# A change to a kernel

A Trainium2 kernel in Tile for eight cores. Each change is traced through the code before it is run; then its result is given, and at the end why.

## The inputs

From the reference program:

~~~python
D_MODEL = 1024
BATCH = 1
SEQ = 256
DEPTH = 2
CTX_LEN = 256
GRID_W = 64
N_HEADS = 8
QK_NOPE_DIM = 128
QK_ROPE_DIM = 64
V_HEAD_DIM = 128
Q_LORA_RANK = 256
KV_LORA_RANK = 256
ROPE_BASE = 10000.0
Q_BLOCK = 128
MLA_SCALE = (QK_NOPE_DIM + QK_ROPE_DIM) ** -0.5
MLA_WIDTH = N_HEADS * V_HEAD_DIM
S5_WIDTH = 1024
S5_GROUP = 16
S5_GROUPS = S5_WIDTH // S5_GROUP
S5_STATE = 64
DT_MIN = 1e-3
DT_MAX = 1e-1
D_FF = 2816
FFN_RESIDUAL_WEIGHT = 0.5
N_ADA = 9
EPS = 1e-6
IN_SPLITS = (Q_LORA_RANK, KV_LORA_RANK, QK_ROPE_DIM, S5_WIDTH, D_MODEL)
IN_COLS = Q_LORA_RANK + KV_LORA_RANK + QK_ROPE_DIM + S5_WIDTH + 2 * D_MODEL
kernel_name = "hybrid_mla_s5_macaron_dit"
~~~

The reference program's inputs, by name, type and shape, before any split over the cores:

~~~text
x: bfloat16 [1, 256, 1024]
c: bfloat16 [1, 1024]
ctx: bfloat16 [1, 256, 1024]
c_ctx: bfloat16 [1024]
ada_w: bfloat16 [2, 1024, 9216]
ada_b: bfloat16 [2, 9216]
norm_pre: bfloat16 [2, 3, 1024]
norm_post: bfloat16 [2, 3, 1024]
ffn_w_gate: bfloat16 [2, 2, 1024, 2816]
ffn_w_up: bfloat16 [2, 2, 1024, 2816]
ffn_w_down: bfloat16 [2, 2, 2816, 1024]
w_in: bfloat16 [2, 1024, 3648]
q_norm: bfloat16 [2, 256]
w_uq: bfloat16 [2, 256, 1536]
kv_norm: bfloat16 [2, 256]
w_ukv: bfloat16 [2, 256, 2048]
w_o_mla: bfloat16 [2, 1024, 1024]
s5_a_re: bfloat16 [2, 2, 64, 64]
s5_a_im: bfloat16 [2, 2, 64, 64]
s5_log_dt: bfloat16 [2, 2, 64]
s5_b_re: bfloat16 [2, 2, 64, 64, 16]
s5_b_im: bfloat16 [2, 2, 64, 64, 16]
s5_c_re: bfloat16 [2, 2, 64, 16, 64]
s5_c_im: bfloat16 [2, 2, 64, 16, 64]
s5_d: bfloat16 [2, 1024]
glu_w: bfloat16 [2, 1024, 1024]
glu_b: bfloat16 [2, 1024]
w_o_s5: bfloat16 [2, 1024, 1024]
w_out: bfloat16 [2, 1024, 1024]
~~~

## The kernel

This version passes the check below. Parts that the changes do not touch are left out, as marked.

~~~python
import math
import ml_dtypes
import numpy as np
import concourse.bass as bass
import concourse.tile as tile
from concourse import mybir
BF = mybir.dt.bfloat16
F32 = mybir.dt.float32
F16 = mybir.dt.float16
I32 = mybir.dt.int32
AF = mybir.ActivationFunctionType
OP = mybir.AluOpType
AX = mybir.AxisListType
PSUM = bass.MemoryType.PSUM
GROUPS = [list(range(8))]
ALL = ("core_a", "core_b", "hbm")
P = 128
DEPTH = 2
EPS = 1e-6
MLA_SCALE = (128 + 64) ** -0.5
TWO_PI_HI = 6.28125
TWO_PI_LO = 2 * math.pi - 6.28125
T = 32
N = 256
# ... lines 25 to 47 left out
def _tables():
# ... lines 49 to 52 left out
    ang = np.concatenate([ar, ar, ac, ac], axis=-1)
# ... lines 54 to 58 left out
    ident = np.eye(128)
    cmask = (p[:, None] // 64 == (p[None, :] // 16) % 2).astype(np.float64)
    bmask = (p[:, None] // 32 == p[None, :] // 32).astype(np.float64)
    return ident, qt, kc, ks, cmask, bmask
def kernel(tc: tile.TileContext, ins: dict, outs: list) -> None:
    nc = tc.nc
    out = outs[0]
    V, S, G, PE, SY = nc.vector, nc.scalar, nc.gpsimd, nc.tensor, nc.sync
    ident_np, qt_np, kc_np, ks_np, cmask_np, bmask_np = _tables()
    bf = ml_dtypes.bfloat16
    import contextlib
    es = contextlib.ExitStack()
    with es:
        cp = es.enter_context(tc.tile_pool(name="cst", bufs=1))
        wp = es.enter_context(tc.tile_pool(name="wts", bufs=1))
        fp = es.enter_context(tc.tile_pool(name="ffw", bufs=2))
        xp = es.enter_context(tc.tile_pool(name="xch", bufs=1))
        ap_ = es.enter_context(tc.tile_pool(name="act", bufs=1))
        s5p = es.enter_context(tc.tile_pool(name="s5w", bufs=1))
        pp = es.enter_context(tc.tile_pool(name="ps", bufs=6, space=PSUM))
        ps_ = es.enter_context(tc.tile_pool(name="pst", bufs=2, space=PSUM))
        def const(name, arr):
            h = nc.inline_tensor(np.ascontiguousarray(arr), name=name)
            return h
        def mm_ps(name):
# ... lines 84 to 114 stand in the diff
            LQ.append((key, dst, src, us))
        def pop(after=None):
            key, dst, src, us = LQ.pop(0)
            if dst is None:
                src()
                return 0.0
            ins_ = SY.dma_start(out=dst, in_=src)
            if after is not None:
                tc.add_manual_dep(ins_.ins, after.ins.name, LDEP, reason="load behind a send")
            return us
# ... lines 125 to 131 left out
        def load_ada(l, sub):
            if l == 0 and sub:
                t = adapair[:, :, 384 * (sub - 1):384 * sub]
            else:
                t = wp.tile([P, 8, 384], BF, name="adaw", tag="adaw")
            v = ins["ada_w"][l].rearrange("(k p) c -> p k c", p=P)
            for h in range(2):
                push(("ada", l, sub), t[:, 4 * h:4 * h + 4], v[:, 4 * h:4 * h + 4, bass.ds(pid * 384 + 3072 * sub, 384)], 1.2)
            return t
        def load_ffn(l, f):
# ... lines 142 to 155 left out
        def load_mixer(l):
# ... lines 157 to 171 left out
            src = w["lat"][:, :, 512:576]
# ... lines 173 to 186 left out
        def load_mixer2(l):
            w = mixw[l]
            key2 = ("mix2", l)
            for nm, src_ in (("omla", "w_o_mla"), ("glu", "glu_w"), ("os5", "w_o_s5")):
                w[nm] = wp.tile([P, 8, 128], BF, name="w" + nm, tag="w" + nm)
                v = ins[src_][l].rearrange("(k p) c -> p k c", p=P)
                for h in range(2):
                    push(key2, w[nm][:, 4 * h:4 * h + 4], v[:, 4 * h:4 * h + 4], 0.75)
            w["out"] = wp.tile([P, 8, 1024], BF, name="wout", tag="wout")
            v = ins["w_out"][l].rearrange("(k p) c -> p k c", p=P)
            for k in range(8):
                push(key2, w["out"][:, k], v[:, k], 0.8)
# ... lines 199 to 244 stand in the diff
                n = cc.remote_dma_broadcast_einops(dst, src, remote_sem=recv, **pat)
# ... lines 246 to 258 stand in the diff
            mv = mps[:, 0:6].rearrange("p (i v) -> p i v", v=2)
            for i in range(3):
# ... lines 261 to 279 stand in the diff
            r0 = ap_.tile([P, 2 * T], F32, name="nwr", tag="nwr" + tg)
            a, b, r0 = a[:, 0:w], b[:, 0:w], r0[:, 0:w]
            V.tensor_scalar(r0.bitcast(I32), m.bitcast(I32), -0.5, 1597463007.0, OP.mult, OP.add)
# ... lines 283 to 286 left out
        def rstd_of(sq, nk, scale, tg):
            st = sm_ps("st")
# ... lines 289 to 295 left out
        def bk(t):
            return t.unsqueeze(2).to_broadcast([P, 8, T])
# ... lines 298 to 304 stand in the diff
            V.tensor_tensor(xa[:], X[s][:], bk(A[:]), OP.mult)
            rt = rstd_of(sq, 8, 1.0 / 1024, s)
            V.tensor_tensor(xa[:], xa[:], bt(rt[:]), OP.mult)
            h = xp.tile([P, 8, T], F16, name="hs", tag="hs" + s)
# ... lines 309 to 315 stand in the diff
            yg = ap_.tile([P, 8, T], F32, name="yg", tag="yg" + s)
            V.tensor_tensor(yg[:], y, bk(Gt[:]), OP.mult)
            rt = rstd_of(sq, 8, scale / 1024, s)
            V.tensor_tensor(yg[:], yg[:], bt(rt[:]), OP.mult)
            xn = ap_.tile([P, 8, T], F32, name=f"X{s}", tag=f"X{s}", bufs=2)
            V.tensor_tensor(xn[:], X[s][:], yg[:], OP.add)
            X[s] = xn
        def gather_h(h, s):
# ... lines 324 to 329 stand in the diff
            hr = gather_h(h, s)
            yield
            need(("ffn", l, f))
            wg, wu, wd = ffw[l, f]
            act = ap_.tile([P, 3, N], BF, name="act", tag="act" + s)
            for m in range(3):
                mw = 128 if m < 2 else 96
                gu = mm_ps("gu")
                for i, wt in enumerate((wg, wu)):
                    for k in range(8):
                        PE.matmul(gu[0:mw, 256 * i:256 * i + 256], wt[:, k, 128 * m:128 * m + mw], hr[:, :, k, :],
                                  start=(k == 0), stop=(k == 7))
# ... lines 342 to 347 stand in the diff
                for j in range(2):
                    dm = 2 * m2 + j
                    for k in range(3):
                        kw = 128 if k < 2 else 96
                        PE.matmul(dps[:, 256 * j:256 * j + 256], wd[0:kw, k, 128 * dm:128 * dm + 128], act[0:kw, k],
# ... lines 353 to 358 stand in the diff
                    V.tensor_copy(dst[:, 0], src[:, 0])
                    S.copy(dst[:, 1], src[:, 1])
            rcv = xp.tile([P, 8, 8 * T], BF, name="rcv", tag="rcv" + s)
            exchange(rcv[:], snd[:].rearrange("p s m t -> p s (m t)"), "s" + s, rearrange="R p S f -> S p R f")
            yield
# ... lines 364 to 367 left out
        mixw = {}
        s5w = {}
        E = V
        def s5_load(l):
            b = s5p.tile([P, 2, 8, 16], BF, name="s5b", tag=f"s5b{l}")
            c = s5p.tile([P, 2, 2, 64], BF, name="s5c", tag=f"s5c{l}")
            for i, nm in enumerate(("re", "im")):
                S.dma_start(out=b[:, i], in_=ins["s5_b_" + nm][l].rearrange("d (q g) n c -> (g n) (d q) c", g=2))
                S.dma_start(out=c[:, i], in_=ins["s5_c_" + nm][l].rearrange("d g c n -> (g c) d n"))
# ... lines 377 to 410 stand in the diff
            rt = s5p.tile([P, 9, 16], F32, name="s5rt", tag="s5q3")
            tb = taus[:, 0:9].unsqueeze(2).to_broadcast([P, 9, 16])
            V.tensor_tensor(rt[:], r.unsqueeze(1).to_broadcast([P, 9, 16]), tb, OP.mult)
# ... lines 414 to 444 stand in the diff
                br, bi = s5raw[l][0][:, 0], s5raw[l][0][:, 1]
                frb = fr[:, 8 * l:8 * l + 8].unsqueeze(2).to_broadcast([P, 8, 16])
                fib = fi[:, 8 * l:8 * l + 8].unsqueeze(2).to_broadcast([P, 8, 16])
                o = slice(8 * l, 8 * l + 8)
# ... lines 449 to 534 stand in the diff
                    for i in range(2):
# ... lines 536 to 547 stand in the diff
        qrow = cp.tile([P, 1], F32, name="qrow")
        qtab_h = const("qtab", qt_np.astype(bf))
        ktab_h = const("ktab", np.stack([kc_np, ks_np], 1).astype(bf))
        qtab = cp.tile([P, N], BF, name="qtab")
        ktab = cp.tile([P, 2, T], BF, name="ktab")
        def late_consts():
            SY.dma_start(out=qmask[:], in_=qm_h[:])
            SY.dma_start(out=qrow[:], in_=qrow_h[:])
            SY.dma_start(out=qtab[:], in_=qtab_h[:])
            SY.dma_start(out=ktab[:], in_=ktab_h[:][:, :, bass.ds(pid * T, T)])
        def mixer(l):
            last = l == DEPTH - 1
            w = mixw[l]
            segs = ("c", "x")
            osegs = (1,) if last else (0, 1)
            s0 = osegs[0]
            hr, lat, gate, kq, zr, z2s, orc, zzr, att, yrc, wops = ({} for _ in range(11))
            sh = {}
            st = {}
            u = ap_.tile([P, 2, N], BF, name="u", tag="u", bufs=1)
            um = s5p.tile([P, 4, 2, N], BF, name="um", tag="s5PT")
            kn = ap_.tile([P, 2, N], F16, name="kn", tag="kn", bufs=1)
            vv = ap_.tile([P, 4, P], BF, name="vv", tag="vv", bufs=1)
            def enter(s):
                h = sublayer_in(l, s, 1)
                hr[s] = gather_h(h, s)
                sh[s] = h
            def latents(s):
# ... lines 576 to 580 left out
                nr = 6 if s == "x" else 5
# ... lines 582 to 602 left out
                if s == "x":
# ... lines 604 to 607 left out
                    V.tensor_tensor(ls[:, 4], k1[:], k2[:], OP.add)
# ... lines 609 to 611 left out
                exchange(lr[:], ls[:], "l" + s, repeat="R p k t -> S p k R t")
                lat[s] = lr[:].rearrange("p k r t -> p k (r t)")
            def inputs(s):
                si = segs.index(s)
                ups = mm_ps("ups")
                for k in range(8):
                    PE.matmul(ups[:, 0:N], w["ugg"][:, 0, k], hr[s][:, :, k, :], start=(k == 0), stop=(k == 7))
                S.copy(u[:, si], ups[:, 0:N])
                for q in range(4):
                    V.tensor_scalar(um[:, q, si], u[:, si], qmask[:, q:q + 1], None, OP.mult)
            def gates(s):
                gps = mm_ps("gps")
                for i in range(2):
                    for k in range(8):
                        PE.matmul(gps[:, N * i:N * i + N], w["ugg"][:, 1 + i, k], hr[s][:, :, k, :], start=(k == 0), stop=(k == 7))
                gt = ap_.tile([P, 2, N], BF, name="gt", tag="gt" + s, bufs=1)
                S.activation(gt[:].rearrange("p a n -> p (a n)"), gps[:], AF.Tanh, scale=0.5)
                gate[s] = gt
            def states():
                sw = s5w[l]
                Win, rot, rho = sw["Win"], sw["rot"], sw["rho"]
                bps = [mm_ps("bre"), mm_ps("bim")]
                for i in range(2):
# ... lines 635 to 656 left out
                x1 = s5p.tile([P, 512], F32, name="x1", tag="s5e1")
# ... lines 658 to 663 left out
                so = [s5p.tile([P, 8, 64], BF, name="sor", tag="sor"), s5p.tile([P, 8, 64], BF, name="soi", tag="soi")]
# ... lines 665 to 678 left out
            def intra():
                Kb = s5w[l]["Kb"]
# ... lines 681 to 691 left out
            def readout():
                CA = s5w[l]["CA"]
# ... lines 694 to 721 left out
            def keys(s):
                si = segs.index(s)
                kps = mm_ps("knp")
                for k in range(2):
                    PE.matmul(kps[:, 0:N], w["ukv"][:, k, 0:128], lat[s][:, 2 + k], start=(k == 0), stop=(k == 1))
                for c2 in range(2):
                    for k in range(2):
                        PE.matmul(kps[:, N + 128 * c2:N + 128 * c2 + 128], lat[s][:, 2 + k, 128 * c2:128 * c2 + 128], w["ukv"][:, k, 128:256],
                                  start=(k == 0), stop=(k == 1))
                S.copy(kn[:, si], kps[:, 0:N])
                V.tensor_copy(vv[:, 2 * si:2 * si + 2].rearrange("p c d -> p (c d)"), kps[:, N:2 * N])
            def queries(s):
# ... lines 734 to 744 left out
            def scores(s):
                nk = 2 if s == "c" else 4
# ... lines 747 to 764 left out
            def attend(s):
                nk = 2 if s == "c" else 4
                pT = ap_.tile([P, 4, N], BF, name="pT", tag="pT", bufs=1)
                for qc, (pe, dg) in enumerate(att[s]):
                    tp = mm_ps("ptp")
                    for c in range(nk):
                        PE.matmul(tp[:, 128 * c:128 * c + 128], pe[:, 128 * c:128 * c + 128], dg[:], start=True, stop=True)
                    dst = pT[:, 0:nk, 128 * qc:128 * qc + 128]
                    src = tp[:, 0:128 * nk].rearrange("p (c q) -> p c q", c=nk)
                    if qc == 0:
# ... lines 775 to 780 stand in the diff
                osn = xp.tile([P, N], BF, name="osn", tag="osn" + s)
                S.copy(osn[:], ops_[:, 0:N])
                ort = xp.tile([P, 8, N], BF, name="or", tag="snd" + s)
                exchange(ort[:], osn[:], "l" + s, repeat="R p n -> S p R n")
                orc[s] = ort
# ... lines 786 to 792 stand in the diff
                gth = ap_.tile([P, N], F32, name="gth", tag="gth")
                S.activation(gth[:], gps[:, 0:N], AF.Tanh, bias=gb[:, 0:1], scale=0.25)
                zz = xp.tile([P, N], BF, name="zz", tag="zz" + s)
                V.scalar_tensor_tensor(zz[:], gth[:], 1.0, z2s[s][:], OP.add, OP.mult)
# ... lines 797 to 817 left out
            def leave(s):
                wps = sm_ps("wops")
                for mo in range(8):
                    for r in range(8):
                        PE.matmul(wps[:, T * mo:T * mo + T], w["out"][:, r, 128 * mo:128 * mo + 128], yrc[s][:, r], start=(r == 0), stop=(r == 7))
                sublayer_out(l, s, 1, wps[:, 0:256], 0.25)
            import types
            return types.SimpleNamespace(**{k: v for k, v in locals().items() if callable(v)})
# ... lines 826 to 869 stand in the diff
                m.attend("c")
            m.readout()
# ... lines 872 to 879 stand in the diff
            if not last:
                m.mla_out("c")
# ... lines 882 to 921 stand in the diff
        for k in range(8):
            PE.transpose(ot[:, 128 * k:128 * k + 128], xb[:, k], ident)
        os_ = xp.tile([T, 1024], BF, name="os", tag="os")
        V.tensor_copy(os_[:], ot[:])
        of = xp.tile([P, 8, 256], BF, name="of", tag="hrc")
# ... lines 927 to 929 left out
~~~

## The check

Each version is built for the chip and then run in the instruction-level simulator with its race detector on. The run must end, and the outputs must be finite and agree with the reference within bounds. A version can fail by a data race, a semaphore race, a deadlock, NaN or inf, wrong values, a read of memory that it has not written, or a refusal by the build. The simulator fills memory that was never written with NaN and refuses most reads of bytes that still belong to an earlier tile. Tile gives a tile its slot at its first write; tiles of one tag take their slots in the order in which the code first writes them, while other ready work may be reordered; a deadlock over slots is found when the kernel is built.

## Change 1, to the kernel above

~~~diff
--- before.py
+++ after.py
@@ -84,31 +84,34 @@
             return pp.tile([P, 512], F32, name=name, tag="mm")
         def sm_ps(name):
             return ps_.tile([P, 512], F32, name=name, tag="sm")
-        cbf_h = const("cbf", np.concatenate([ident_np, np.ones((128, 128)), cmask_np, bmask_np], 1).astype(bf))
+        cbf_h = const("cbf", np.concatenate([ident_np, np.ones((128, 128))], 1).astype(bf))
         pid = SY.partition_id()
-        rows2 = cp.tile([64, P], BF, name="rows2")
-        V.memset(rows2[:], 0.0)
-        rows1 = cp.tile([P, P], BF, name="rows1")
-        V.memset(rows1[:], 0.0)
-        S.dma_start(out=rows2[0:8, :], in_=ins["c"].rearrange("o (k p) -> (o k) p", p=P))
-        S.dma_start(out=rows2[8:16, :], in_=ins["c_ctx"].rearrange("(k p) -> k p", p=P))
-        cbf = cp.tile([P, 512], BF, name="cbf")
+        rowsA = cp.tile([P, P], BF, name="rowsA")
+        rowsB = cp.tile([P, P], BF, name="rowsB")
+        rowsC = cp.tile([16, P], BF, name="rowsC")
+        rowsD = cp.tile([36, P], BF, name="rowsD")
+        V.memset(rowsA[:], 0.0)
+        S.dma_start(out=rowsC[0:8, :], in_=ins["c"].rearrange("o (k p) -> (o k) p", p=P))
+        S.dma_start(out=rowsC[8:16, :], in_=ins["c_ctx"].rearrange("(k p) -> k p", p=P))
+        cbf = cp.tile([P, 256], BF, name="cbf")
         S.dma_start(out=cbf[:], in_=cbf_h[:])
         ident, ones = cbf[:, 0:128], cbf[:, 128:256]
-        cmask, bmask = cbf[:, 256:384], cbf[:, 384:512]
-        S.dma_start(out=rows1[0:48, :], in_=ins["norm_pre"].rearrange("l s (k p) -> (l s k) p", p=P))
-        S.dma_start(out=rows1[48:96, :], in_=ins["norm_post"].rearrange("l s (k p) -> (l s k) p", p=P))
         xin = xp.tile([2 * T, 1024], BF, name="xin", tag="os")
         S.dma_start(out=xin[0:T, :], in_=ins["ctx"][0])
         S.dma_start(out=xin[T:2 * T, :], in_=ins["x"][0])
-        S.dma_start(out=rows2[16:32, :], in_=ins["s5_a_re"].rearrange("l d (q g) n -> (l d q) (g n)", g=2))
-        S.dma_start(out=rows2[32:48, :], in_=ins["s5_a_im"].rearrange("l d (q g) n -> (l d q) (g n)", g=2))
+        adb = ins["ada_b"].rearrange("l (i p) -> l i p", p=P)
+        S.dma_start(out=rowsA[48:120, :], in_=adb[0])
+        S.dma_start(out=rowsA[0:48, :], in_=ins["norm_pre"].rearrange("l s (k p) -> (l s k) p", p=P))
+        S.dma_start(out=rowsD[0:16, :], in_=ins["s5_a_re"].rearrange("l d (q g) n -> (l d q) (g n)", g=2))
+        S.dma_start(out=rowsD[16:32, :], in_=ins["s5_a_im"].rearrange("l d (q g) n -> (l d q) (g n)", g=2))
         ldt = cp.tile([16, 2], BF, name="ldt")
         S.dma_start(out=ldt[:], in_=ins["s5_log_dt"].rearrange("l d (q g) -> (l d q) g", g=2))
-        S.dma_start(out=rows1[114:118, :], in_=ins["q_norm"].rearrange("l (i p) -> (l i) p", p=P))
-        S.dma_start(out=rows1[118:122, :], in_=ins["kv_norm"].rearrange("l (i p) -> (l i) p", p=P))
-        S.dma_start(out=rows1[122:124, :], in_=ins["glu_b"][:])
-        S.dma_start(out=rows1[124:126, :], in_=ins["s5_d"][:])
+        S.dma_start(out=rowsD[32:34, :], in_=ins["glu_b"][:])
+        S.dma_start(out=rowsD[34:36, :], in_=ins["s5_d"][:])
+        S.dma_start(out=rowsB[0:72, :], in_=adb[1])
+        S.dma_start(out=rowsB[72:120, :], in_=ins["norm_post"].rearrange("l s (k p) -> (l s k) p", p=P))
+        S.dma_start(out=rowsB[120:124, :], in_=ins["q_norm"].rearrange("l (i p) -> (l i) p", p=P))
+        S.dma_start(out=rowsB[124:128, :], in_=ins["kv_norm"].rearrange("l (i p) -> (l i) p", p=P))
         LQ = []
         LDEP = mybir.DependencyInfo(mybir.DependencyClass.Sync, mybir.DependencyReason.DATA)
         def push(key, dst, src, us):
@@ -199,46 +202,23 @@
         adaw = {}
         adaw[0, 0] = load_ada(0, 0)
         need(("ada", 0, 0))
-        ab = ins["ada_b"].rearrange("l (s q p) -> l s q p", s=3, p=P)
-        for l in range(DEPTH):
-            for sub in range(3):
-                o = 96 + 9 * l + 3 * sub
-                SY.dma_start(out=rows1[o:o + 3, :], in_=ab[l, sub, bass.ds(pid * 3, 3)])
         ffw = {}
         ffw[0, 0] = load_ffn(0, 0)
         need(("ffn", 0, 0))
-        colp = cp.tile([P, P], F32, name="colp")
-        tps = ps_.tile([P, P], BF, name="tps", tag="sm")
-        PE.transpose(tps[:], rows1[:], ident)
-        V.tensor_copy(colp[:], tps[:])
-        gains = cp.tile([P, 104], F32, name="gains")
-        V.tensor_scalar(gains[:, 0:96], colp[:, 0:96], 0.375, None, OP.mult)
-        V.tensor_scalar(gains[:, 96:104], colp[:, 114:122], 0.375, None, OP.mult)
-        npre8 = gains[:, 0:48].rearrange("p (l s k) -> p l s k", l=2, s=3)
-        npost8 = gains[:, 48:96].rearrange("p (l s k) -> p l s k", l=2, s=3)
-        adab = colp[:, 96:114].rearrange("p (l i) -> p l i", l=2)
-        qng = gains[:, 96:100].rearrange("p (l i) -> p l i", l=2)
-        kvng = gains[:, 100:104].rearrange("p (l i) -> p l i", l=2)
-        glub = colp[:, 122:124]
-        s5d = colp[:, 124:126]
-        col2 = cp.tile([P, 64], F32, name="col2")
-        tps2 = ps_.tile([P, 64], BF, name="tps2", tag="sm")
-        PE.transpose(tps2[:], rows2[:], ident[0:64, 0:64])
-        V.tensor_copy(col2[:], tps2[:])
-        ldt2 = cp.tile([16, 2, 64], BF, name="ldt2")
-        V.tensor_copy(ldt2[:], ldt[:].unsqueeze(2).to_broadcast([16, 2, 64]))
-        ldtT = cp.tile([P, 16], F32, name="ldtT")
-        tps3 = ps_.tile([P, 16], BF, name="tps3", tag="sm")
-        PE.transpose(tps3[:], ldt2[:].rearrange("p g n -> p (g n)"), ident[0:16, 0:16])
-        V.tensor_copy(ldtT[:], tps3[:])
+        def turned(src, n, name):
+            t = cp.tile([P, n], F32, name=name)
+            ps = ps_.tile([P, P], BF, name="tps", tag="sm")
+            PE.transpose(ps[:, 0:n], src, ident[0:n, 0:n])
+            V.tensor_copy(t[:], ps[:, 0:n])
+            return t
         X = {}
         for s in ("c", "x"):
             X[s] = ap_.tile([P, 8, T], F32, name=f"X{s}", tag=f"X{s}", bufs=2)
-        xps = ps_.tile([P, 8, 2 * T], BF, name="xps", tag="sm")
-        for k in range(8):
-            PE.transpose(xps[:, k], xin[:, 128 * k:128 * k + 128], ident[0:64, 0:64])
-        V.tensor_copy(X["c"][:], xps[:, :, 0:T])
-        V.tensor_copy(X["x"][:], xps[:, :, T:2 * T])
+        gains = cp.tile([P, 104], F32, name="gains")
+        npre8 = gains[:, 0:48].rearrange("p (l s k) -> p l s k", l=2, s=3)
+        npost8 = gains[:, 48:96].rearrange("p (l s k) -> p l s k", l=2, s=3)
+        qng = gains[:, 96:100].rearrange("p (l i) -> p l i", l=2)
+        kvng = gains[:, 100:104].rearrange("p (l i) -> p l i", l=2)
         def exchange(dst, src, stream, quota=1.2, **pat):
             with tc.collective(replica_groups=GROUPS, shared_outs=[dst], sems=1, stream=stream) as cc:
                 (recv,) = cc.sems
@@ -246,13 +226,9 @@
                 trig = cc.last_trigger
                 cc.wait_inc(recv, n, acquire=[dst])
             release(quota, trig)
-        silt = cp.tile([P, 16], F32, name="silt")
-        S.activation(silt[:], col2[:, 0:16], AF.Tanh, scale=0.5)
-        silc = cp.tile([P, 8, 2], BF, name="silc")
-        V.scalar_tensor_tensor(silc[:].rearrange("p k v -> p v k"), silt[:].rearrange("p (v k) -> p v k", v=2), 1.0,
-                               col2[:, 0:16].rearrange("p (v k) -> p v k", v=2), OP.add, OP.mult)
         mods = {}
-        def modulation(l, sub):
+        adab = {}
+        def mod_send(l, sub):
             need(("ada", l, sub))
             w = adaw[l, sub]
             mps = sm_ps("mps")
@@ -261,19 +237,29 @@
                 for k in range(8):
                     PE.matmul(mv[:, i], w[:, k, 128 * i:128 * i + 128], silc[:, k], start=(k == 0), stop=(k == 7))
             msend = ap_.tile([P, 3, 2], F32, name="msend", tag="msend")
-            V.scalar_tensor_tensor(msend[:], mv, 0.5, adab[:, l, 3 * sub:3 * sub + 3].unsqueeze(2).to_broadcast([P, 3, 2]), OP.mult, OP.add)
+            V.tensor_scalar(msend[:], mv, 0.5, None, OP.mult)
             mrecv = cp.tile([P, 24, 2], F32, name=f"mrecv{l}{sub}")
             exchange(mrecv[:].rearrange("p (r i) v -> p r (i v)", r=8), msend[:].rearrange("p i v -> p (i v)"), "mod",
                      repeat="R p f -> S p R f")
+            return mrecv
+        def mod_use(l, sub, mrecv, which=("c", "x")):
+            bias = adab[l][:, 24 * sub:24 * sub + 24]
             mt = mrecv[:].rearrange("p (m k) v -> p m k v", m=3)
-            for vi, s in enumerate(("x", "c")):
+            for s in which:
                 if l == 1 and s == "c" and sub == 2:
                     continue
+                vi = ("x", "c").index(s)
+                md = cp.tile([P, 24], F32, name=f"M{l}{s}{sub}")
+                V.tensor_tensor(md[:], mrecv[:, :, vi], bias, OP.add)
                 A = cp.tile([P, 8], F32, name=f"A{l}{s}{sub}")
-                V.scalar_tensor_tensor(A[:], mt[:, 1, :, vi], 1.0, npre8[:, l, sub], OP.add, OP.mult)
-                Gt = cp.tile([P, 8], F32, name=f"G{l}{s}{sub}")
-                V.scalar_tensor_tensor(Gt[:], mt[:, 2, :, vi], 0.5, npost8[:, l, sub], OP.mult, OP.mult)
-                mods[l, s, sub] = (A, mt[:, 0, :, vi], Gt)
+                V.scalar_tensor_tensor(A[:], md[:, 8:16], 1.0, npre8[:, l, sub], OP.add, OP.mult)
+                mods[l, s, sub] = [A, md[:, 0:8], md[:, 16:24], None]
+        def gate_gain(l, s, sub):
+            md = mods[l, s, sub]
+            if md[3] is None:
+                md[3] = cp.tile([P, 8], F32, name=f"G{l}{s}{sub}")
+                V.scalar_tensor_tensor(md[3][:], md[2], 0.5, npost8[:, l, sub], OP.mult, OP.mult)
+            return md[3]
         def newton(rt, m, w, tg):
             a = ap_.tile([P, 2 * T], F32, name="nwa", tag="nwa" + tg)
             b = ap_.tile([P, 2 * T], F32, name="nwb", tag="nwb" + tg)
@@ -298,7 +284,7 @@
         def bt(t):
             return t.unsqueeze(1).to_broadcast([P, 8, T])
         def sublayer_in(l, s, sub):
-            A, B, _ = mods[l, s, sub]
+            A, B = mods[l, s, sub][0:2]
             sq = ap_.tile([P, 8, T], BF, name="sq", tag="sq" + s)
             S.activation(sq[:], X[s][:], AF.Square)
             xa = ap_.tile([P, 8, T], F32, name="xa", tag="xa" + s)
@@ -309,7 +295,7 @@
             V.tensor_tensor(h[:], xa[:], bk(B), OP.add)
             return h
         def sublayer_out(l, s, sub, yps, scale):
-            _, _, Gt = mods[l, s, sub]
+            Gt = gate_gain(l, s, sub)
             y = yps.rearrange("p (k t) -> p k t", k=8)
             sq = ap_.tile([P, 8, T], BF, name="sq", tag="sq" + s)
             S.activation(sq[:], y, AF.Square)
@@ -324,6 +310,17 @@
             hr = xp.tile([P, 8, 8, T], F16, name="hr", tag="hr" + s)
             exchange(hr[:], h[:], "s" + s, repeat="R p k t -> S p R k t")
             return hr
+        FQ = []
+        def fill(us):
+            while FQ and us > 0:
+                c = next(FQ[0], None)
+                if c is None:
+                    FQ.pop(0)
+                else:
+                    us -= c
+        def drain_fill():
+            fill(1e9)
+        late = {}
         def ffn(l, f, s):
             sub = 0 if f == 0 else 2
             h = sublayer_in(l, s, sub)
@@ -342,6 +339,7 @@
                 sg = ap_.tile([P, N], BF, name="sg", tag="sg", bufs=2)
                 S.activation(sg[0:mw], gu[0:mw, 0:256], AF.Silu)
                 V.tensor_tensor(act[0:mw, m], sg[0:mw], gu[0:mw, 256:512], OP.mult)
+                fill(1.3)
             snd = xp.tile([P, 8, 8, T], BF, name="snd", tag="snd" + s)
             for m2 in range(4):
                 dps = mm_ps("dps")
@@ -353,6 +351,7 @@
                                   start=(k == 0), stop=(k == 2))
                 dst = snd[:, :, 2 * m2:2 * m2 + 2, :].rearrange("p s m t -> p m s t")
                 src = dps[:].rearrange("p (m s t) -> p m s t", m=2, s=8)
+                fill(0.3)
                 if m2 < 3:
                     (V.tensor_copy if m2 == 1 else S.copy)(dst, src)
                 else:
@@ -377,34 +376,51 @@
             return b, c
         CA = s5p.tile([P, 2, 2, 9, 4, 2, 16], BF, name="s5CA")
         Bm = s5p.tile([P, 2, 2, 4, 2, 16], BF, name="s5Bm")
+        Kb = s5p.tile([P, 2, 8, P], BF, name="s5Kb")
         G.memset(CA[:], 0.0)
         G.memset(Bm[:], 0.0)
+        G.memset(Kb[:], 0.0)
         taus = s5p.tile([P, 64], F32, name="taus")
         G.iota(taus[:], pattern=[[1, 64]], base=0, channel_multiplier=0, allow_small_or_imprecise_dtypes=True)
-        def sincos(dst_s, dst_c, ang, w, half=None):
-            reduce_angle(ang, w)
+        def reduce_angle(ang, w):
+            ki = s5p.tile([P, 512], I32, name="ki", tag="s5q4")
+            kf = s5p.tile([P, 512], F32, name="kf", tag="s5q5")
+            c = 0.1 + w / 1900
+            V.tensor_scalar(ki[:, 0:w], ang, 1.0 / (2 * math.pi), None, OP.mult)
+            yield c
+            V.tensor_copy(kf[:, 0:w], ki[:, 0:w])
+            yield c
+            V.scalar_tensor_tensor(ang, kf[:, 0:w], -TWO_PI_HI, ang, OP.mult, OP.add)
+            yield 2 * c
+            V.scalar_tensor_tensor(ang, kf[:, 0:w], -TWO_PI_LO, ang, OP.mult, OP.add)
+            yield 2 * c
+            V.tensor_scalar(ang, ang, 3.1415925, -3.1415925, OP.min, OP.max)
+            yield c
+        def sincos(dst_s, dst_c, ang, w):
+            yield from reduce_angle(ang, w)
             S.activation(dst_s, ang, AF.Sin)
             a2 = s5p.tile([P, 512], F32, name="ang2", tag="s5q3")
             V.tensor_scalar(a2[:, 0:w], ang, math.pi / 2, None, OP.add)
-            reduce_angle(a2[:, 0:w], w)
+            yield 0.1 + w / 1900
+            yield from reduce_angle(a2[:, 0:w], w)
             S.activation(dst_c, a2[:, 0:w], AF.Sin)
-        def reduce_angle(ang, w):
-            ki = s5p.tile([P, 512], I32, name="ki", tag="s5q4")
-            kf = s5p.tile([P, 512], F32, name="kf", tag="s5q5")
-            V.tensor_scalar(ki[:, 0:w], ang, 1.0 / (2 * math.pi), None, OP.mult)
-            V.tensor_copy(kf[:, 0:w], ki[:, 0:w])
-            V.scalar_tensor_tensor(ang, kf[:, 0:w], -TWO_PI_HI, ang, OP.mult, OP.add)
-            V.scalar_tensor_tensor(ang, kf[:, 0:w], -TWO_PI_LO, ang, OP.mult, OP.add)
-            V.tensor_scalar(ang, ang, 3.1415925, -3.1415925, OP.min, OP.max)
         f72 = lambda t: t.rearrange("p a b -> p (a b)")
-        sm = s5p.tile([P, 20, 16], F32, name="s5sm")
+        sm = s5p.tile([P, 16, 16], F32, name="s5sm")
         pw = s5p.tile([P, 2, 9, 16], F32, name="s5pw")
+        pwb = s5p.tile([P, 2, 9, 16], BF, name="s5pwb")
         mag = s5p.tile([P, 9, 16], F32, name="s5mag")
         at = s5p.tile([P, 9, 16], F32, name="s5at")
-        Bd = s5p.tile([P, 2, 16, 16], F32, name="s5B")
-        def s5_early():
-            are, aim = col2[:, 16:32], col2[:, 32:48]
-            (dt, r, th, t1, t2, t3, em1, er, s2, sn, nr, ni, den, fr, fi, ang) = [sm[:, i] for i in range(16)]
+        Bd = s5p.tile([P, 2, 16, 16], BF, name="s5B")
+        ldtT = s5p.tile([P, 16], F32, name="ldtT")
+        def s5_first():
+            late["D"] = turned(rowsD[:], 36, "colD")
+            are, aim = late["D"][:, 0:16], late["D"][:, 16:32]
+            ldt2 = s5p.tile([16, 2, 64], BF, name="ldt2", tag="s5q3")
+            V.tensor_copy(ldt2[:], ldt[:].unsqueeze(2).to_broadcast([16, 2, 64]))
+            tps3 = ps_.tile([P, 16], BF, name="tps3", tag="sm")
+            PE.transpose(tps3[:], ldt2[:].rearrange("p g n -> p (g n)"), ident[0:16, 0:16])
+            V.tensor_copy(ldtT[:], tps3[:])
+            dt, r, th, t1 = [sm[:, i] for i in range(4)]
             S.activation(dt, ldtT[:], AF.Exp)
             V.tensor_tensor(r, are, dt, OP.mult)
             V.tensor_tensor(th, aim, dt, OP.mult)
@@ -414,31 +430,39 @@
             V.tensor_tensor(at[:], th.unsqueeze(1).to_broadcast([P, 9, 16]), tb, OP.mult)
             S.activation(mag[:], rt[:], AF.Exp)
             S.activation(t1, r, AF.Tanh, scale=0.5)
-            yield
-            sincos(f72(pw[:, 1]), f72(pw[:, 0]), f72(at[:]), 144)
+        def s5_early():
+            are, aim = late["D"][:, 0:16], late["D"][:, 16:32]
+            (dt, r, th, t1, t2, t3, em1, er, s2, nr, ni, den, fr, fi) = [sm[:, i] for i in range(14)]
+            yield from sincos(f72(pw[:, 1]), f72(pw[:, 0]), f72(at[:]), 144)
             V.tensor_scalar(t2, t1, -1.0, 1.0, OP.mult, OP.add)
             V.reciprocal(t3, t2)
             V.scalar_tensor_tensor(em1, t1, 2.0, t3, OP.mult, OP.mult)
             V.tensor_scalar(er, em1, 1.0, None, OP.add)
+            yield 0.5
             S.activation(s2, at[:, 1], AF.Sin, scale=0.5)
+            V.tensor_tensor(t2, are, are, OP.mult)
+            V.tensor_tensor(t3, aim, aim, OP.mult)
+            V.tensor_tensor(t2, t2, t3, OP.add)
+            V.reciprocal(den, t2)
+            yield 0.5
             V.tensor_tensor(t1, s2, s2, OP.mult)
             V.scalar_tensor_tensor(t1, t1, -2.0, er, OP.mult, OP.mult)
             V.tensor_tensor(nr, t1, em1, OP.add)
             V.tensor_tensor(ni, er, pw[:, 1, 1], OP.mult)
-            V.tensor_tensor(t1, are, are, OP.mult)
-            V.tensor_tensor(t2, aim, aim, OP.mult)
-            V.tensor_tensor(t1, t1, t2, OP.add)
-            V.reciprocal(den, t1)
+            yield 0.5
             V.tensor_tensor(t1, nr, are, OP.mult)
             V.tensor_tensor(t2, ni, aim, OP.mult)
             V.tensor_tensor(t1, t1, t2, OP.add)
             V.tensor_tensor(fr, t1, den, OP.mult)
+            yield 0.5
             V.tensor_tensor(t1, ni, are, OP.mult)
             V.tensor_tensor(t2, nr, aim, OP.mult)
             V.tensor_tensor(t1, t1, t2, OP.subtract)
             V.tensor_tensor(fi, t1, den, OP.mult)
-            V.tensor_tensor(pw[:, 0], pw[:, 0], mag[:], OP.mult)
-            V.tensor_tensor(pw[:, 1], pw[:, 1], mag[:], OP.mult)
+            yield 0.5
+            V.tensor_tensor(pwb[:, 0], pw[:, 0], mag[:], OP.mult)
+            V.tensor_tensor(pwb[:, 1], pw[:, 1], mag[:], OP.mult)
+            yield 0.4
             bt1 = s5p.tile([P, 8, 16], F32, name="s5bt1", tag="s5q4")
             bt2 = s5p.tile([P, 8, 16], F32, name="s5bt2", tag="s5q5")
             for l in range(DEPTH):
@@ -449,86 +473,82 @@
                 V.tensor_tensor(bt1[:], br, frb, OP.mult)
                 V.tensor_tensor(bt2[:], bi, fib, OP.mult)
                 V.tensor_tensor(Bd[:, 0, o], bt1[:], bt2[:], OP.subtract)
+                yield 0.6
                 V.tensor_tensor(bt1[:], br, fib, OP.mult)
                 V.tensor_tensor(bt2[:], bi, frb, OP.mult)
                 V.tensor_tensor(Bd[:, 1, o], bt1[:], bt2[:], OP.add)
+                yield 0.6
         def s5_params(l):
             c = s5raw[l][1]
             w = s5w[l] = {}
+            Win = s5p.tile([P, 2, 2, 8, P], BF, name="s5Win", tag="s5Win")
+            PT = s5p.tile([P, 2, 8, 4, 2, 16], BF, name="s5PT", tag="s5PT")
+            G.memset(PT[:], 0.0)
             ph = s5p.tile([P, 8, 64], F32, name="s5ph", tag="s5ph")
             V.tensor_tensor(ph[:], at[:, 8, 8 * l:8 * l + 8].unsqueeze(2).to_broadcast([P, 8, 64]),
                             taus[:].unsqueeze(1).to_broadcast([P, 8, 64]), OP.mult)
+            yield 0.6
             rot = s5p.tile([P, 2, 8, 64], BF, name="s5rot", tag="s5rot")
-            sincos(f72(rot[:, 1]), f72(rot[:, 0]), f72(ph[:]), 512)
+            yield from sincos(f72(rot[:, 1]), f72(rot[:, 0]), f72(ph[:]), 512)
             rho = s5p.tile([P, 8, 64], F32, name="s5rho", tag="s5rho")
             V.tensor_copy(rho[:], mag[:, 8, 8 * l:8 * l + 8].unsqueeze(2).to_broadcast([P, 8, 64]))
             V.memset(rho[:, :, 0:1], 0.0)
             w["rot"], w["rho"] = rot, rho
-            yield
-            cdup = s5p.tile([P, 2, 2, 2, 64], BF, name="s5cd", tag="s5e2")
+            yield 0.4
+            cdup = s5p.tile([P, 2, 2, 2, 64], BF, name="s5cd", tag="s5q4")
             V.tensor_copy(cdup[:], c[:].unsqueeze(3).to_broadcast([P, 2, 2, 2, 64]))
-            CT = s5p.tile([P, 2, 2, 4, 16], F32, name="s5CT", tag="s5CT")
+            CT = s5p.tile([P, 2, 2, 4, 16], BF, name="s5CT", tag="s5CT")
             for d in range(2):
                 for i in range(2):
                     cps = ps_.tile([P, P], BF, name="cps", tag="sm")
                     PE.transpose(cps[:], cdup[:, i, d].rearrange("p u n -> p (u n)"), ident)
                     cv = cps[:].rearrange("p (q g c) -> p q g c", q=4, g=2)
-                    V.tensor_copy(CT[0:64, i, d], cv[0:64, :, 0])
-                    V.tensor_copy(CT[64:128, i, d], cv[64:128, :, 1])
-            Win = s5p.tile([P, 2, 2, 8, P], BF, name="s5Win", tag="s5Win")
-            PT = s5p.tile([P, 2, 8, 4, 2, 16], BF, name="s5PT", tag="s5PT")
-            G.memset(PT[:], 0.0)
-            e1 = s5p.tile([P, 9, 4, 16], F32, name="s5e1", tag="s5e1")
-            e2 = s5p.tile([P, 9, 4, 16], F32, name="s5e2", tag="s5e2")
+                    S.copy(CT[0:64, i, d], cv[0:64, :, 0])
+                    S.copy(CT[64:128, i, d], cv[64:128, :, 1])
+                yield 0.3
+            def scatter(dst, src, scale):
+                for h in range(2):
+                    S.activation(dst[64 * h:64 * h + 64, :, :, h], src[64 * h:64 * h + 64], AF.Copy, scale=scale)
             for d in range(2):
                 lo = 8 * l + 4 * d
-                pr = pw[:, 0, :, lo:lo + 4].unsqueeze(3).to_broadcast([P, 9, 4, 16])
-                pi = pw[:, 1, :, lo:lo + 4].unsqueeze(3).to_broadcast([P, 9, 4, 16])
+                pr = pwb[:, 0, :, lo:lo + 4].unsqueeze(3).to_broadcast([P, 9, 4, 16])
+                pi = pwb[:, 1, :, lo:lo + 4].unsqueeze(3).to_broadcast([P, 9, 4, 16])
                 cr = CT[:, 0, d].unsqueeze(1).to_broadcast([P, 9, 4, 16])
                 ci = CT[:, 1, d].unsqueeze(1).to_broadcast([P, 9, 4, 16])
-                E.tensor_tensor(e1[:], pr, cr, OP.mult)
-                E.tensor_tensor(e2[:], pi, ci, OP.mult)
-                for h in range(2):
-                    E.tensor_tensor(CA[64 * h:64 * h + 64, d, 0, :, :, h], e1[64 * h:64 * h + 64], e2[64 * h:64 * h + 64], OP.subtract)
-                E.tensor_tensor(e1[:], pr, ci, OP.mult)
-                E.tensor_tensor(e2[:], pi, cr, OP.mult)
-                E.tensor_tensor(e1[:], e1[:], e2[:], OP.add)
-                for h in range(2):
-                    V.tensor_scalar_mul(CA[64 * h:64 * h + 64, d, 1, :, :, h], e1[64 * h:64 * h + 64], -1.0)
                 bR, bI = Bd[:, 0, lo:lo + 4], Bd[:, 1, lo:lo + 4]
                 for h in range(2):
-                    V.tensor_copy(Bm[64 * h:64 * h + 64, d, 0, :, h], bR[64 * h:64 * h + 64])
-                    V.tensor_copy(Bm[64 * h:64 * h + 64, d, 1, :, h], bI[64 * h:64 * h + 64])
-                yield
+                    S.copy(Bm[64 * h:64 * h + 64, d, 0, :, h], bR[64 * h:64 * h + 64])
+                    S.copy(Bm[64 * h:64 * h + 64, d, 1, :, h], bI[64 * h:64 * h + 64])
+                prj, pij = pwb[:, 0, 0:8, lo:lo + 4], pwb[:, 1, 0:8, lo:lo + 4]
                 if d == 0:
-                    prj = pw[:, 0, 0:8, lo:lo + 4][:, ::-1]
-                    pij = pw[:, 1, 0:8, lo:lo + 4][:, ::-1]
-                else:
-                    prj = pw[:, 0, 0:8, lo:lo + 4]
-                    pij = pw[:, 1, 0:8, lo:lo + 4]
+                    prj, pij = prj[:, ::-1], pij[:, ::-1]
                 prj = prj.unsqueeze(3).to_broadcast([P, 8, 4, 16])
                 pij = pij.unsqueeze(3).to_broadcast([P, 8, 4, 16])
                 bRb = bR.unsqueeze(1).to_broadcast([P, 8, 4, 16])
                 bIb = bI.unsqueeze(1).to_broadcast([P, 8, 4, 16])
-                f1 = s5p.tile([P, 9, 4, 16], F32, name="s5f1", tag="s5e1")
-                f2 = s5p.tile([P, 9, 4, 16], F32, name="s5f2", tag="s5e2")
-                E.tensor_tensor(f1[:, 0:8], prj, bRb, OP.mult)
-                E.tensor_tensor(f2[:, 0:8], pij, bIb, OP.mult)
-                for h in range(2):
-                    E.tensor_tensor(PT[64 * h:64 * h + 64, 0, :, :, h], f1[64 * h:64 * h + 64, 0:8], f2[64 * h:64 * h + 64, 0:8], OP.subtract)
-                E.tensor_tensor(f1[:, 0:8], prj, bIb, OP.mult)
-                E.tensor_tensor(f2[:, 0:8], pij, bRb, OP.mult)
-                for h in range(2):
-                    E.tensor_tensor(PT[64 * h:64 * h + 64, 1, :, :, h], f1[64 * h:64 * h + 64, 0:8], f2[64 * h:64 * h + 64, 0:8], OP.add)
+                for n, dst, x0, y0, x1, y1, op, sc in (
+                        (9, CA[:, d, 0], pr, cr, pi, ci, OP.subtract, 1.0),
+                        (9, CA[:, d, 1], pr, ci, pi, cr, OP.add, -1.0),
+                        (8, PT[:, 0], prj, bRb, pij, bIb, OP.subtract, 1.0),
+                        (8, PT[:, 1], prj, bIb, pij, bRb, OP.add, 1.0)):
+                    e1 = s5p.tile([P, 9, 4, 16], BF, name="s5e1", tag="s5e1")
+                    e2 = s5p.tile([P, 9, 4, 16], BF, name="s5e2", tag="s5e2")
+                    V.tensor_tensor(e1[:, 0:n], x0, y0, OP.mult)
+                    yield 0.5
+                    V.tensor_tensor(e2[:, 0:n], x1, y1, OP.mult)
+                    yield 0.5
+                    V.tensor_tensor(e1[:, 0:n], e1[:, 0:n], e2[:, 0:n], op)
+                    scatter(dst, e1[:, 0:n], sc)
+                    yield 0.5
                 for i in range(2):
                     for jh in range(2):
                         wps = ps_.tile([P, 4, P], BF, name="wps", tag="sm")
                         for j4 in range(4):
                             PE.transpose(wps[:, j4], PT[:, i, 4 * jh + j4].rearrange("p q g c -> p (q g c)"), ident)
-                        S.copy(Win[:, d, i, 4 * jh:4 * jh + 4], wps[:])
-                yield
-            Kb = s5p.tile([P, 2, 8, P], BF, name="s5Kb", tag="s5Kb")
-            K0 = s5p.tile([P, 2, P], F32, name="s5K0", tag="s5e1")
+                        V.tensor_copy(Win[:, d, i, 4 * jh:4 * jh + 4], wps[:])
+                        yield 0.4
+            K0 = s5p.tile([P, 2, P], BF, name="s5K0", tag="s5e1")
+            V.memset(K0[:], 0.0)
             for d in range(2):
                 for h in range(2):
                     kps = sm_ps("kps")
@@ -536,12 +556,18 @@
                         PE.matmul(kps[:], Bm[:, d, i].rearrange("p q g c -> p (q g c)"),
                                   CA[:, d, i, 4 * h:4 * h + 4].rearrange("p a q g c -> p (a q g c)"), start=(i == 0), stop=(i == 1))
                     kv = kps[:].rearrange("p (a m) -> p a m", a=4)
-                    V.tensor_tensor(Kb[:, d, 4 * h:4 * h + 4], kv, bmask.unsqueeze(1).to_broadcast([P, 4, P]), OP.mult)
-                    if h == 0:
-                        V.tensor_tensor(K0[:, d], kv[:, 0], bmask, OP.mult)
+                    for q in range(4):
+                        o = slice(32 * q, 32 * q + 32)
+                        if h == 0:
+                            S.copy(K0[o, d, o], kv[o, 0, o])
+                            S.copy(Kb[o, d, 1:4, o], kv[o, 1:4, o])
+                        else:
+                            S.copy(Kb[o, d, 4:8, o], kv[o, :, o])
+                    yield 0.2
             V.tensor_tensor(K0[:, 0], K0[:, 0], K0[:, 1], OP.add)
-            V.scalar_tensor_tensor(Kb[:, 0, 0], ident, s5d[:, l:l + 1], K0[:, 0], OP.mult, OP.add)
+            V.scalar_tensor_tensor(Kb[:, 0, 0], ident, late["D"][:, 34 + l:35 + l], K0[:, 0], OP.mult, OP.add)
             w["CA"], w["Win"], w["Kb"] = CA, Win, Kb
+            yield 0.4
         qmask = cp.tile([P, 4], F32, name="qmask")
         qm_h = const("qm", (np.arange(128)[:, None] // 32 == np.arange(4)[None, :]).astype(np.float32))
         qrow_h = const("qrow", (np.arange(128)[:, None] < 64).astype(np.float32))
@@ -775,6 +801,10 @@
                         V.tensor_copy(dst, src)
                     else:
                         S.copy(dst, src)
+                att[s] = pT
+            def attend2(s):
+                nk = 2 if s == "c" else 4
+                pT = att[s]
                 ops_ = mm_ps("ops")
                 for c in range(nk):
                     PE.matmul(ops_[:, 0:N], vv[:, c], pT[:, c], start=(c == 0), stop=(c == nk - 1))
@@ -786,7 +816,7 @@
             def glu(s):
                 need(("mix2", l))
                 gb = ap_.tile([P, 1], F32, name="gb", tag="gb")
-                V.tensor_scalar(gb[:], glub[:, l:l + 1], 0.5, None, OP.mult)
+                V.tensor_scalar(gb[:], late["D"][:, 32 + l:33 + l], 0.5, None, OP.mult)
                 gps = mm_ps("glup")
                 for r in range(8):
                     PE.matmul(gps[:, 0:N], w["glu"][:, r], zr[s][:, r], start=(r == 0), stop=(r == 7))
@@ -826,44 +856,13 @@
         def go(*gens):
             for g in gens:
                 next(g, None)
-        modulation(0, 0)
-        s5raw = {l: s5_load(l) for l in range(DEPTH)}
-        late_consts()
-        for sub in (1, 2):
-            adaw[0, sub] = load_ada(0, sub)
-        mixw[0] = load_mixer(0)
-        e5 = s5_early()
-        go(e5)
-        fc, fx = ffn(0, 0, "c"), ffn(0, 0, "x")
-        go(fc, fx)
-        go(e5)
-        p5 = s5_params(0)
-        go(p5, fc, p5, p5, fx, p5, p5, p5)
-        modulation(0, 1)
-        modulation(0, 2)
-        load_mixer2(0)
-        m = mixer(0)
-        go(fc)
-        m.enter("c")
-        m.latents("c")
-        go(fx)
-        m.enter("x")
-        m.latents("x")
-        adaw[1, 0] = load_ada(1, 0)
-        ffw[0, 1] = load_ffn(0, 1)
         def middle(m, last):
-            m.inputs("c")
             if not last:
-                m.gates("c")
-            m.keys("c")
-            if not last:
-                m.queries("c")
+                m.scores("c")
             m.inputs("x")
             m.states()
             m.gates("x")
             m.intra()
-            if not last:
-                m.scores("c")
             m.keys("x")
             m.queries("x")
             if not last:
@@ -872,8 +871,11 @@
             if not last:
                 m.gelu("c")
             m.gelu("x")
+            if not last:
+                m.attend2("c")
             m.scores("x")
             m.attend("x")
+            m.attend2("x")
             if not last:
                 m.glu("c")
             m.glu("x")
@@ -882,40 +884,102 @@
                 m.s5_out("c")
             m.mla_out("x")
             m.s5_out("x")
-        middle(m, False)
-        modulation(1, 0)
-        adaw[1, 1] = load_ada(1, 1)
-        m.leave("c")
-        fc, fx = ffn(0, 1, "c"), ffn(0, 1, "x")
-        go(fc)
-        m.leave("x")
-        go(fx)
-        ffw[1, 0] = load_ffn(1, 0)
-        p5 = s5_params(1)
-        go(fc, p5, fx, p5)
-        modulation(1, 1)
-        mixw[1] = load_mixer(1)
-        load_mixer2(1)
-        adaw[1, 2] = load_ada(1, 2)
-        go(fc)
-        fc = ffn(1, 0, "c")
-        go(fc, p5, fx)
-        fx = ffn(1, 0, "x")
-        go(fx, p5)
-        modulation(1, 2)
-        go(fc, p5, p5, fx, p5)
-        ffw[1, 1] = load_ffn(1, 1)
-        m = mixer(1)
-        go(fc)
-        m.enter("c")
-        m.latents("c")
-        go(fx)
-        m.enter("x")
-        m.latents("x")
-        middle(m, True)
-        m.leave("x")
-        fx = ffn(1, 1, "x")
-        go(fx, fx, fx)
+        ENG = mybir.EngineType
+        with tc.manual_schedule(engines={ENG.PE, ENG.Activation, ENG.DVE}):
+            colC = turned(rowsC[:], 16, "colC")
+            silt = cp.tile([P, 16], F32, name="silt")
+            S.activation(silt[:], colC[:], AF.Tanh, scale=0.5)
+            silc = cp.tile([P, 8, 2], BF, name="silc")
+            V.scalar_tensor_tensor(silc[:].rearrange("p k v -> p v k"), silt[:].rearrange("p (v k) -> p v k", v=2), 1.0,
+                                   colC[:].rearrange("p (v k) -> p v k", v=2), OP.add, OP.mult)
+            xps = ps_.tile([P, 8, 2 * T], BF, name="xps", tag="sm")
+            for k in range(8):
+                PE.transpose(xps[:, k], xin[:, 128 * k:128 * k + 128], ident[0:64, 0:64])
+            V.tensor_copy(X["c"][:], xps[:, :, 0:T])
+            V.tensor_copy(X["x"][:], xps[:, :, T:2 * T])
+            mr00 = mod_send(0, 0)
+            colA = turned(rowsA[:], P, "colA")
+            adab[0] = colA[:, 48:120]
+            V.tensor_scalar(gains[:, 0:48], colA[:, 0:48], 0.375, None, OP.mult)
+            s5raw = {l: s5_load(l) for l in range(DEPTH)}
+            late_consts()
+            for sub in (1, 2):
+                adaw[0, sub] = load_ada(0, sub)
+            mixw[0] = load_mixer(0)
+            s5_first()
+            mod_use(0, 0, mr00, ("c",))
+            fc, fx = ffn(0, 0, "c"), ffn(0, 0, "x")
+            go(fc)
+            mod_use(0, 0, mr00, ("x",))
+            go(fx)
+            colB = turned(rowsB[:], P, "colB")
+            adab[1] = colB[:, 0:72]
+            V.tensor_scalar(gains[:, 48:104], colB[:, 72:128], 0.375, None, OP.mult)
+            FQ += [s5_early(), s5_params(0)]
+            go(fc)
+            mr01 = mod_send(0, 1)
+            go(fx)
+            mr02 = mod_send(0, 2)
+            mod_use(0, 1, mr01)
+            load_mixer2(0)
+            m = mixer(0)
+            go(fc)
+            m.enter("c")
+            m.latents("c")
+            mod_use(0, 2, mr02)
+            m.inputs("c")
+            m.gates("c")
+            drain_fill()
+            go(fx)
+            m.enter("x")
+            m.keys("c")
+            m.queries("c")
+            m.latents("x")
+            adaw[1, 0] = load_ada(1, 0)
+            ffw[0, 1] = load_ffn(0, 1)
+            middle(m, False)
+            mr10 = mod_send(1, 0)
+            adaw[1, 1] = load_ada(1, 1)
+            m.leave("c")
+            fc, fx = ffn(0, 1, "c"), ffn(0, 1, "x")
+            go(fc)
+            mod_use(1, 0, mr10)
+            m.leave("x")
+            go(fx)
+            ffw[1, 0] = load_ffn(1, 0)
+            FQ.append(s5_params(1))
+            go(fc)
+            mr11 = mod_send(1, 1)
+            go(fx)
+            mod_use(1, 1, mr11)
+            mixw[1] = load_mixer(1)
+            load_mixer2(1)
+            adaw[1, 2] = load_ada(1, 2)
+            go(fc)
+            fc = ffn(1, 0, "c")
+            go(fc)
+            go(fx)
+            fx = ffn(1, 0, "x")
+            go(fx)
+            go(fc)
+            mr12 = mod_send(1, 2)
+            go(fx)
+            mod_use(1, 2, mr12, ("x",))
+            drain_fill()
+            ffw[1, 1] = load_ffn(1, 1)
+            m = mixer(1)
+            go(fc)
+            m.enter("c")
+            m.latents("c")
+            m.inputs("c")
+            go(fx)
+            m.enter("x")
+            m.keys("c")
+            m.latents("x")
+            middle(m, True)
+            m.leave("x")
+            fx = ffn(1, 1, "x")
+            go(fx, fx, fx)
         xb = ap_.tile([P, 8, T], BF, name="xb", tag="xb")
         V.tensor_copy(xb[:], X["x"][:])
         ot = ps_.tile([T, 1024], BF, name="ot", tag="sm")
~~~

### Trace

1. The hunks, in order.
 - Constants: `cbf` shrinks to 256 columns (no `cmask`, `bmask`); `rows1`, `rows2` become `rowsA`..`rowsD`; `ada_b` is loaded whole.
 - `colp`, `col2`, `ldtT` transposes become `turned` (tag "sm").
 - `modulation` splits into `mod_send`, `mod_use`; `gate_gain` is lazy.
 - `FQ`, `fill`, `drain_fill` are added; `ffn` calls `fill(1.3)` three times and `fill(0.3)` four times.
 - S5 setup: one shared `Kb`, bf16 temporaries, generators that yield costs, `PT` (tag "s5PT") memset at the start of `s5_params`, evacuations on ScalarE.
 - `attend` splits off `attend2`; `glu` reads `late["D"]`.
 - The main sequence is reordered under `manual_schedule` for PE, Activation and DVE.

2. Row tiles: is any transposed row unwritten? `rowsA` is memset, then rows 48:120 (72 = 9216/128) and 0:48. `rowsB` has 72 + 48 + 4 + 4 = 128 rows. `rowsC` has 16. `rowsD` has 16 + 16 + 2 + 2 = 36. `turned` uses `ident[0:n, 0:n]` with n = 16, 128, 36, 128. All rows are written. Visible uses of `glub`, `s5d`, `col2` and `bmask` are replaced; whether left-out lines use `cmask` is not shown.

3. Modulation bias: does the gathered order match? Rank r sends blocks i = 0..2 of its 384 columns, landing at 3r + i. The last is 3·7 + 2 = 23. `mt` views these as m·8 + k, and `adab[l][:, 24*sub:24*sub+24]` lists the same 3072 columns in blocks of 128. Index 0, 10 and 23 match. `npost8` is first read by `gate_gain` in `sublayer_out`, after `gains[:, 48:104]` is written from `colB`.

4. `K0` and `Kb`: the diagonal 32-blocks are copied with partition starts 0, 32, 64, 96; the rest comes from `G.memset(Kb[:], 0.0)` and `V.memset(K0[:], 0.0)`. `Kb[:, 0, 0]` is fully written by the `scalar_tensor_tensor`. `Kb[:, 1, 0]` keeps zeros, and its contribution is in `K0[:, 1]`. ScalarE reads PSUM and writes SBUF, which the Trainium skill's PSUM page permits. Closed.

5. Slots under a fixed order. Tag "s5PT" in pool `s5p` (bufs=1) has two claimants: `PT` in `s5_params`, and `um = s5p.tile([P, 4, 2, N], BF, name="um", tag="s5PT")` in `mixer`. Both are 4096 bytes per partition, one slot. `um` is first written in `inputs`: `V.tensor_scalar(um[:, q, si], u[:, si], ...)`. The new sequence runs `m.inputs("c")`, `m.gates("c")`, then `drain_fill()`. Has `s5_params(0)` ended before `m.inputs("c")`? That turns on the fills.

6. The fills, by hand. `FQ += [s5_early(), s5_params(0)]` stands after both first `go` calls, so only the second advance of `fc` and of `fx` fills before `m.inputs("c")`.
 - In `s5_early`, w = 144 gives c = 0.176; one `reduce_angle` costs 7c = 1.23.
 - fc, first `fill(1.3)`: 1.23, then 0.176, stop. Second: 1.23, then 0.5, stop. Third: 0.5 three times, stop.
 - fc, the four `fill(0.3)`: 0.5, 0.4, 0.6, 0.6.
 - fx, first `fill(1.3)`: 0.6, 0.6, leaving 0.1; `s5_early` ends and is popped; `s5_params(0)` starts, emits `G.memset(PT[:], 0.0)` and the `ph` multiply, and yields 0.6.
 - w = 512 gives c = 0.369. Second: 0.369, 0.369, 0.738. Third: 0.738, 0.369, 0.369.
 - The four `fill(0.3)`: 0.369, 0.369, 0.738, 0.738.
 After that, `s5_params(0)` stands inside the second `reduce_angle`. `CT`, every `scatter` into `PT` and every `Win` transpose are still ahead. Total cost is about 31 against budgets of 10.2, so no overshoot closes the gap.

7. Is there another call that advances the queue in between? Up to `m.inputs("c")` come `mod_send(0, 1)`, `go(fx)`, `mod_send(0, 2)`, `mod_use`, `load_mixer2`, the third advance of `fc` (`sublayer_out`), `enter`, `latents`. `exchange` calls `release`, which predates `fill`; unchanged left-out lines cannot name a function that this diff introduces. So nothing advances it.

8. What the first write of `um` needs. `PT` was first written earlier in the code and holds the only slot. It is released only after its last accessors: `S.activation(dst[...])` through `scatter(PT[:, 0] ...)`, and `PE.transpose(wps[:, j4], PT[:, i, 4 * jh + j4]...)` for d = 0 and 1. These are emitted in `drain_fill()`, after `inputs`. Could VectorE pass over the `um` write? DVE is among the engines of `manual_schedule`, so the code's order should stand there. The scatters read `e1`, made by `V.tensor_tensor(e1[:, 0:n], ...)`, which stands behind the `um` write on VectorE. So `um` waits for `PT`'s release, `PT`'s release waits for scatters and transposes, those wait for `e1`, and `e1` is queued behind `um`.

9. Would the opposite slot order help? With `um` first, `PT`'s memset would wait until `um` is released, whose readers are not shown but whose x half is written by `m.inputs("x")` in `middle`, after `drain_fill()` on the same VectorE. The drain's VectorE `Win` copies would need `PT`. That closes a cycle too. For layer 1, by contrast, `drain_fill()` precedes `m = mixer(1)` and its `inputs`, so that slot passes cleanly.

10. Remaining places. `ldt2`, `rt` and `ang2` share "s5q3" in order, each consumed before the next first write. `cdup` on "s5q4" follows the last `ki` and `bt1`. `e1`/`e2` rotate on one slot, with the scatter reading before the next multiply: ScalarE's scatter has no later VectorE dependency, so it drains. The `pT` split keeps one slot, and `attend2("c")` precedes `attend("x")`; that order is sound.

11. Weighing. The one fault is the "s5PT" cycle between `um` and `PT` in layer 0. It does not depend on timing, since all counts in step 6 are fixed when the code is traced. It should be met when slots are assigned, before any value is computed. The forecast is a deadlock, probably reported while the kernel is built.

Verdict before the run: it deadlocks (chance of passing: 4 in 100).

### Result

The version deadlocked.

~~~text
concourse.bass_interp.DeadlockException: Deadlock detected!
Tile wuq_2482 (needed by I-2797, InstDMACopy from kernel.py::124) is waiting for a slot of tag 'wuq' (without tag= or offset=, a tile's tag is its name) of pool 'wts' (bufs=1); all of that tag's slots are held by wuq_257.
Tile wukv_2483 (needed by I-2798, InstDMACopy from kernel.py::124) is waiting for a slot of tag 'wukv' (without tag= or offset=, a tile's tag is its name) of pool 'wts' (bufs=1); all of that tag's slots are held by wukv_258.
Tile sor_3500 (needed by I-3502, InstMemset from kernel.py::694) is waiting for a slot of tag 'sor' (without tag= or offset=, a tile's tag is its name) of pool 's5w' (bufs=1); all of that tag's slots are held by sor_1463.
Tile soi_3501 (needed by I-3503, InstMemset from kernel.py::695) is waiting for a slot of tag 'soi' (without tag= or offset=, a tile's tag is its name) of pool 's5w' (bufs=1); all of that tag's slots are held by soi_1464.
Tile wlat_2480 (needed by I-2788, InstDMACopy from kernel.py::124) is waiting for a slot of tag 'wlat' (without tag= or offset=, a tile's tag is its name) of pool 'wts' (bufs=1); all of that tag's slots are held by wlat_255.
Tile um_716 (needed by I-904, InstTensorScalarPtr from kernel.py::647) is waiting for a slot of tag 's5PT' of pool 's5w' (bufs=1); all of that tag's slots are held by s5PT_569.
Tile womla_2485 (needed by I-2813, InstDMACopy from kernel.py::124) is waiting for a slot of tag 'womla' (without tag= or offset=, a tile's tag is its name) of pool 'wts' (bufs=1); all of that tag's slots are held by womla_711.
If the tiles on a line above must be live at the same time, raise bufs= for their tag or give some of them another tag.
Core 0, ins I-905, InstTensorScalarPtr from kernel.py::647 deadlocked waiting for instruction I-904, InstTensorScalarPtr from kernel.py::647 to start in instruction I-905
[cut]
~~~

## Trying a fix

Steps 5 to 8 found this fault: `um_716`, first written by I-904, waits for the "s5PT" slot held by `s5PT_569`. The repair must finish `s5_params(0)` before `m.inputs("c")`. Moving `drain_fill()` does so without another slot; layer 1 already has that order. The log is cut.

~~~diff
--- before.py
+++ after.py
@@ -928,7 +928,7 @@
             m.latents("c")
             mod_use(0, 2, mr02)
+            drain_fill()
             m.inputs("c")
             m.gates("c")
-            drain_fill()
             go(fx)
             m.enter("x")
~~~

All scatters into `PT` and transposes that read it now precede the first write of `um` in code order, so VectorE can reach the `e1` products that the scatters need, and the slot is released. No tile grows. The lines move only past `inputs` and `gates`, and neither feeds the S5 setup. What may remain is a fault hidden by the deadlock: bf16 rounding in the S5 parameters, or an ordering fault among the reordered exchanges. A pass is likelier than not. Chance of passing: 77 in 100.

The patched version passed the check.

The pass confirms that finishing `s5_params(0)` before `m.inputs("c")` removes the cycle. The patched version was not run on a chip. The patch cures the fault and keeps the generators and fills. In the code's order the matmuls of `inputs` and `gates` now stand behind the whole drain, although only the first `um` write needs the slot, and it needs only the uses of `PT` to be past. So the try's "must" is too strict: a drain just before that write, or a tag of its own for `um` if another 4096 bytes per partition fit, would also break this cycle. Neither was run.

## Why change 1 failed

A slot is taken at first write, tiles of one tag take it in code order, and a one-slot tag is free again only after the last use of its holder. The first two parts come from the check's text; the third shows in the message, where `s5PT_569` still holds the slot. The change wrote `um` in `m.inputs("c")` and left the scatters and transposes of layer 0's `PT` to the later `drain_fill()`; they need `e1`, which VectorE makes behind the blocked `um` write. Before the change, six `p5` advances finished `s5_params(0)`, which had five yields, before `mixer(0)` was built, so no use of layer 0's `PT` stood behind a write of that layer's `um`.

On a chip. The build stops while the instructions are being ordered, so no program exists and nothing reaches a chip.

The trace in hindsight. The forecast was right. Step 6 decided it by running the fills by hand, and step 8 closed the cycle; the counts recompute: 7c = 1.23 at w = 144, c = 0.369 at w = 512, about 31 against 10.2. Step 1 has two false details, on which the verdict does not rest: `ldtT` does not go through `turned` but keeps its own `PE.transpose` in `s5_first`, and the `Win` evacuations move from ScalarE to VectorE, as step 9 has it. The slot order that step 9 supposes is excluded by the check's text, and the message shows the other one. Step 2 left uses of `cmask` in left-out lines open; the patched version passes without defining it, so no such use stands in the way. Its pass also bears out step 9 on layer 1, whose slot passes cleanly.

To carry over. When setup work becomes a generator advanced by budgets, add up the yields reached before each later tile of a shared one-slot tag is first written. Under a fixed engine order, no use of the earlier tile may stand behind that first write, either on its own engine or through something that it waits for. Emitting the last use before the write is the simple way to ensure this.
